# A change to a kernel

A Trainium2 kernel in raw Bass. Each change is traced through the code before it is run; then its result is given, and at the end why.

## The inputs

From the reference program:

~~~python
D_MODEL = 1024
BATCH = 1
SEQ = 512
DEPTH = 1
GRID_W = 64
HEAD_DIM = 64
A_HEADS = D_MODEL // (2 * HEAD_DIM)
A_KV_HEADS = A_HEADS // 4
A_WINDOW = 128
A_BLOCK = 128
B_HEADS = D_MODEL // (2 * HEAD_DIM)
B_KH_MAX = 8
B_KW = 16
D_FF = 4 * D_MODEL
EPS = 1e-6
A_WIDTH = A_HEADS * HEAD_DIM
A_KV_WIDTH = A_KV_HEADS * HEAD_DIM
B_WIDTH = B_HEADS * HEAD_DIM
IN_WIDTH = A_WIDTH + 2 * A_KV_WIDTH + 3 * B_WIDTH + 2 * D_MODEL
DEPTH_2 = 2
N_Q_HEADS = 8
N_KV_HEADS = 2
GQA_GROUP = N_Q_HEADS // N_KV_HEADS
ATTN_WIDTH = N_Q_HEADS * HEAD_DIM
KV_WIDTH = N_KV_HEADS * HEAD_DIM
N_CONV_GROUPS = 8
CONV_WIDTH = N_CONV_GROUPS * HEAD_DIM
MIX_WIDTH = ATTN_WIDTH + CONV_WIDTH
CONV_K = 3
WINDOW = 128
BLOCK = 128
D_FF_2 = 2816
NORM_EPS = 1e-6
Q_END = ATTN_WIDTH
K_END = Q_END + KV_WIDTH
V_END = K_END + KV_WIDTH
CB_END = V_END + CONV_WIDTH
CC_END = CB_END + CONV_WIDTH
CH_END = CC_END + CONV_WIDTH
IN_WIDTH_2 = CH_END
_drawn_inputs = setup_inputs
def setup_inputs(seed=0):
    out = dict(first_inputs(seed))
    for name, value in second_inputs(seed + 1).items():
        if name != "x":
            out[name + "_2"] = value
    return out
def setup_inputs(seed=0):
    import zlib
    import numpy as np
    out = dict(_drawn_inputs(seed))
    spreads = {}
    factors = {'norm_mix': 5.75,
     'b_gate': 21.407,
     'sink': 8.0,
     'rpb': 4.143,
     'attn_sink_2': 3.43,
     'norm_mlp': 6.297}
    for name, (base, spread) in spreads.items():
        noise = np.random.default_rng([zlib.crc32(name.encode()), seed]).standard_normal(out[name].shape)
        drawn = base * np.exp(spread * noise) if base else spread * noise
        out[name] = __import__('jax').numpy.asarray(drawn.astype(out[name].dtype))
    for name, factor in factors.items():
        out[name] = (out[name] * factor).astype(out[name].dtype)
    return out
~~~

## The kernel

This version passes the check below. Parts that the changes do not touch are left out, as marked.

~~~python
from contextlib import ExitStack
import numpy as np
import concourse.bass as bass
from concourse import mybir
F32 = mybir.dt.float32
F32R = mybir.dt.float32r
ALU = mybir.AluOpType
ACT = mybir.ActivationFunctionType
AX_X = mybir.AxisListType.X
P = 128
TOKENS = 512
D_MODEL = 1024
HEAD = 64
HEADS = 8
KV_HEADS = 2
GROUP = HEADS // KV_HEADS
BLOCK = 128
BLOCKS = TOKENS // BLOCK
KT = D_MODEL // P
FF_CHUNK = 8
# ... lines 21 to 26 left out
SCALE = HEAD ** -0.5
# ... lines 28 to 30 left out
GRID_R = TOKENS // GRID_W
# ... lines 32 to 36 left out
REL_PAD = (BLOCK_C - 1 + SPAN_C) * GRID_R
class Semaphore:
    def __init__(self, handle):
        self.handle, self.value = handle, 0
# ... lines 41 to 43 left out
class Queues:
    def __init__(self, engines):
        self.todo = {name: [] for name in engines}
        self.seen = {name: {} for name in engines}
        self.done = {}
    def wait(self, engine, *tokens):
# ... lines 50 to 52 left out
        for semaphore, value in highest.items():
# ... lines 54 to 56 left out
            self.todo[engine].append(lambda e, h=semaphore.handle, v=value: e.wait_ge(h, v))
    def issue(self, engine, make, after=(), signal=True):
        self.wait(engine, *after)
        if not signal:
            self.todo[engine].append(make)
            return None
        token = self.done[engine].next(1)
        self.todo[engine].append(lambda e, h=token[0].handle: make(e).then_inc(h, 1))
        return token
    def dma(self, engine, make, semaphore, after=()):
        self.wait(engine, *after)
        token = semaphore.next(16)
        self.todo[engine].append(lambda e, h=semaphore.handle: make(e).then_inc(h, 16))
        return token
class Ring:
    def __init__(self, buffers):
        self.buffers, self.users, self.at = list(buffers), [()] * len(buffers), -1
    def take(self):
        self.at = (self.at + 1) % len(self.buffers)
        free, self.users[self.at] = self.users[self.at], None
        assert free is not None, "still in use"
        return (self, self.at), self.buffers[self.at], free
def release(slot, *tokens):
    ring, at = slot
    ring.users[at] = tokens
def two_blocks(nc, dram, out):
# ... lines 83 to 85 left out
    with stack:
        def sbuf(name, shape, dt=F32, on=stack):
            return on.enter_context(nc.sbuf_tensor(name, shape, dt))
        def semaphore(name):
            return Semaphore(stack.enter_context(nc.semaphore(name)))
        x = sbuf("x", [P, KT, TOKENS])
        h_hi = sbuf("h_hi", [P, KT, TOKENS], F32R)
        h_lo = sbuf("h_lo", [P, KT, TOKENS], F32R)
        n_units = 3
        w_raw = [sbuf(f"w_raw{i}", [P, UNIT]) for i in range(n_units)]
        w_hi = [sbuf(f"w_hi{i}", [P, UNIT], F32R) for i in range(n_units)]
        w_lo = [sbuf(f"w_lo{i}", [P, UNIT], F32R) for i in range(n_units)]
        rms_inv = sbuf("rms_inv", [P, TOKENS])
        square_sum = sbuf("square_sum", [P, TOKENS])
        temps = Ring([sbuf(f"temp{i}", [P, TOKENS]) for i in range(5)])
        identity = sbuf("identity", [P, P])
        ones = sbuf("ones", [P, P])
        dist_1 = sbuf("dist_1", [P, 3 * BLOCK])
        dist_2 = sbuf("dist_2", [P, 2 * BLOCK])
        eps_col = sbuf("eps_col", [P, 1])
        root_ready = sbuf("root_ready", [P, 1])
        gains = sbuf("gains", [P, 10, KT])
        gain_product = sbuf("gain_product", [P, KT])
        gate_bias = sbuf("gate_bias", [P, 2 * KT])
        sinks = sbuf("sinks", [P, 3, HEADS])
        sinks_8 = sbuf("sinks_8", [P, 3, HEADS])
        conv_w = sbuf("conv_w", [P, LAYERS_2, 4, 3])
        row_max = sbuf("row_max", [P, 2, HEADS])
        neg_max = sbuf("neg_max", [P, 2, HEADS])
        sink_shift = sbuf("sink_shift", [P, 2, HEADS])
        sink_exp = sbuf("sink_exp", [P, 2, HEADS])
        row_sum = sbuf("row_sum", [P, 2, HEADS])
        row_inv = sbuf("row_inv", [P, 2, HEADS])
        def phase(tensors, on):
            return [sbuf(n, s, d, on) for n, s, d in tensors]
        ff_phase, mix1, mix2 = ExitStack(), ExitStack(), ExitStack()
        ff_ring = FF_CHUNK + 2
        with ff_phase:
# ... lines 124 to 130 stand in the diff
                ("probs_1", [P, 3, GROUP, 3 * BLOCK], F32)], mix1)
            with ExitStack() as kv_part:
                kb_hi, kb_lo = phase([("kb_hi", [P, 4, TOKENS], F32R), ("kb_lo", [P, 4, TOKENS], F32R)], kv_part)
                (vb,) = phase([("vb", [P, BLOCKS + 1, HEADS, HEAD], F32)], kv_part)
# ... lines 135 to 141 stand in the diff
            with ExitStack() as part_m:
# ... lines 143 to 150 stand in the diff
                ("probs_2", [P, 3, GROUP, 2 * BLOCK], F32)], mix2)
            cv_hi, cv_lo = phase([("cv_hi", [P, 4, TOKENS], F32R), ("cv_lo", [P, 4, TOKENS], F32R)], mix2)
            conv_c, conv_u, conv_y = phase([("conv_c", [P, TOKENS], F32), ("conv_u", [P, TOKENS + 2], F32),
                                            ("conv_y", [P, TOKENS], F32)], mix2)
        psum = [stack.enter_context(nc.psum_tensor(f"bank{i}", [P, TOKENS], F32)) for i in range(8)]
        dense_banks, score_banks, turn_banks = Ring(psum[0:3]), Ring(psum[3:5]), Ring(psum[5:7])
        value_bank = Ring(psum[7:8])
        for name in engines[:4]:
            q.done[name] = semaphore(f"{name}_done")
        landed = [semaphore(f"weights_landed{i}") for i in range(n_units)]
        consts_landed = [semaphore(f"consts_landed{i}") for i in range(8)]
        x_landed = [semaphore(f"x_landed{i}") for i in range(KT)]
        x_back = [semaphore(f"x_back{i}") for i in range(KT)]
        rel_landed = semaphore("rel_landed")
        rel_stored = semaphore("rel_stored")
        bias_landed = semaphore("bias_landed")
        out_stored = semaphore("out_stored")
        def barrier():
            return [(s, s.value) for s in q.done.values() if s.value]
        def load_const(i, dst, src):
            return q.dma("sync", lambda e: e.dma_start(dst, src), consts_landed[i])
        ones_ready = q.issue("vector", lambda e: e.memset(ones[:, :], 1.0))
        eps_ready = q.issue("vector", lambda e: e.memset(eps_col[:, :], EPS))
        unit_ready = []
        raw_free = [()] * n_units
        split_free = [()] * n_units
        units = plan_units(dram)
        lo_engine = ["vector"]
        fetched = {}
        def fetch_unit(u):
            if u in fetched:
                return fetched[u]
            s, (src, width) = u % n_units, units[u]
            fetched[u] = q.dma("sync", lambda e: e.dma_start(w_raw[s][:, 0:width], src), landed[s], after=raw_free[s])
            return fetched[u]
        gains_in = load_const(0, gains[:, :, :], dram["gains"])
        x_ready = []
        for m in range(KT):
            x_ready.append(q.dma("sync", lambda e, m=m: e.dma_start(x[:, m, :], dram["x"][m * P:(m + 1) * P, :]), x_landed[m]))
            if m < n_units:
                fetch_unit(m)
        identity_in = load_const(3, identity[:, :], dram["identity"])
        dist1_in = load_const(1, dist_1[:, :], dram["dist_1"])
        dist2_in = load_const(2, dist_2[:, :], dram["dist_2"])
        sinks_in = load_const(5, sinks[:, :, :], dram["sinks"].partition_broadcast(P))
        gate_bias_in = load_const(4, gate_bias[:, :], dram["gate_bias"])
        conv_w_in = load_const(6, conv_w[:, :, :, :], dram["conv_w"])
        def split_unit(u):
            s, width = u % n_units, units[u][1]
            raw_here = fetch_unit(u)
            hi = q.issue("scalar", lambda e: e.activation(w_hi[s][:, 0:width], w_raw[s][:, 0:width], ACT.Copy),
                         after=[raw_here, *split_free[s]])
            lo = q.issue(lo_engine[0], lambda e: e.tensor_tensor(w_lo[s][:, 0:width], w_raw[s][:, 0:width],
                                                                 w_hi[s][:, 0:width].bitcast(F32), ALU.subtract),
                         after=[hi, raw_here, *split_free[s]])
            raw_free[s] = (lo,)
            unit_ready.append(lo)
# ... lines 208 to 212 left out
        def later(slots, step):
            start_beside([(slots, step)])
# ... lines 215 to 221 left out
        def dense(k_tiles, columns, act, ready, last_of_unit=True, banks=dense_banks):
            u = current[0]
            slot, bank, bank_free = banks.take()
            q.wait("tensor", unit_ready[u], *bank_free)
            for k in range(k_tiles):
                q.wait("tensor", *ready(k))
                token = k_step(u, bank, k, k_tiles, columns, act)
                if k < k_tiles - 1:
                    next_slot()
            if last_of_unit:
                next_unit(token)
            next_slot()
            return slot, bank, token
        def dense_pair(k_tiles, act, ready):
            u, taken, results = current[0], [dense_banks.take() for _ in range(2)], []
            for ks in (range(k_tiles - 1), (k_tiles - 1,)):
                for n, (_, bank, bank_free) in enumerate(taken):
                    q.wait("tensor", unit_ready[u + n], *bank_free)
                    for k in ks:
                        q.wait("tensor", *ready(k))
# ... lines 242 to 247 left out
        def k_step(u, bank, k, k_tiles, columns, act):
            s, width = u % n_units, units[u][1] // k_tiles
            hi, lo = act(k)
            lhs = slice(k * width + columns, k * width + columns + P)
            for n, (w, a) in enumerate(((w_hi[s], hi), (w_hi[s], lo), (w_lo[s], hi))):
                first, last = k == 0 and n == 0, k == k_tiles - 1 and n == 2
# ... lines 254 to 300 left out
        def dense_h():
            if first_results:
                return first_results.pop(0)
            result = dense(KT, 0, act_h, lambda k: h_ready[k])
            h_read[0] = (result[2],)
            if pending_norm[0]:
                pending_norm[0]()
                pending_norm[0] = None
            return result
        def split_into(value, hi, lo, after, hi_after=(), lo_engine="vector"):
# ... lines 311 to 321 left out
        def square_tile(m, into=square_sum, state="sum", scale=1.0, engine="gpsimd"):
# ... lines 323 to 326 left out
            slot, temp, free = temps.take()
# ... lines 328 to 336 left out
        def sum_partitions(ring, state="sum", source=square_sum):
            slot, bank, free = ring.take()
# ... lines 339 to 342 left out
        def inverse_root(dst, value, scale, bias, after, before=()):
            tslot, temp, tfree = temps.take()
            root = q.issue("scalar", lambda e: e.activation(temp[:, :], value, ACT.Sqrt, bias=bias, scale=scale),
                           after=[*after, eps_ready, *tfree])
            done = q.issue("vector", lambda e: e.reciprocal(dst[:, :], temp[:, :]), after=[root, *before])
# ... lines 348 to 353 left out
        def norm_finish_twice():
            slot1, bank1, summed1 = sum_partitions(value_bank)
            slot2, bank2, summed2 = sum_partitions(turn_banks, "sum_scaled", scaled_square_sum)
            tslot, temp, tfree = temps.take()
            part = q.issue("vector", lambda e: e.tensor_scalar(temp[:, :], bank1[:, :], EPS / D_MODEL, EPS * EPS, ALU.mult, ALU.add),
                           after=[summed1, *tfree])
            value = q.issue("vector", lambda e: e.scalar_tensor_tensor(temp[:, :], bank2[:, :], 1 / D_MODEL, temp[:, :], ALU.mult, ALU.add),
# ... lines 361 to 366 left out
        def scaled(result, dst, view=None, after=()):
            slot, bank, done = result
            src, scale = bank[:, :], rms_inv[:, :]
            if view is not None:
                src, scale, dst = view(src), view(scale), dst.rearrange("p (c r) -> p c r", r=GRID_R)
            token = q.issue("vector", lambda e: e.tensor_tensor(dst, src, scale, ALU.mult),
                            after=[done, rms_state["ready"], *after])
            release(slot, token)
            return token
        def by_column(ap):
            return ap.rearrange("p (r c) -> p c r", r=GRID_R)
        def split_later(slot, value, hi, lo, ready, after):
            hi_done = q.issue("scalar", lambda e: e.activation(hi, value, ACT.Copy), after=after)
            def rest():
                lo_done = q.issue("vector", lambda e: e.tensor_tensor(lo, value, hi.bitcast(F32), ALU.subtract), after=[hi_done, *after])
                ready.append(lo_done)
                release(slot, lo_done)
            later(2, rest)
        def project_split(hi, lo, ready, view=None, after=()):
            result = dense_h()
            slot, temp, free = temps.take()
            z = scaled(result, temp[:, :], view, after=free)
            split_later(slot, temp[:, :], hi, lo, ready, [z, *after])
        def project_v(dst, heads, chunks, view=None, after=()):
            result = dense_h()
            slot, temp, free = temps.take()
            z = scaled(result, temp[:, :], view, after=free)
            ready = []
            def turn(c0):
                part = chunks[c0:c0 + 4]
                bslot, bank, bfree = turn_banks.take()
                q.wait("tensor", z, identity_in, *bfree)
                for n, (start, rows) in enumerate(part):
                    turned = q.issue("tensor", lambda e, n=n, start=start, rows=rows: e.transpose(
                        bank[0:rows, n * P:(n + 1) * P], temp[:, start:start + rows], identity[:, :]),
                        signal=n == len(part) - 1)
                runs = []
                for n, (_, rows) in enumerate(part):
                    if runs and runs[-1][2] == rows:
                        runs[-1][1] = n + 1
                    else:
                        runs.append([n, n + 1, rows])
                for a, b, rows in runs:
                    src = bank[0:rows, a * P:b * P].rearrange("p (c h d) -> p c h d", c=b - a, h=2)
                    d = dst[0:rows, c0 + a:c0 + b, heads[0]:heads[0] + 2, :]
                    copied = q.issue("scalar", lambda e, src=src, d=d: e.activation(d, src, ACT.Copy), after=[turned, *after])
                release(bslot, copied)
                ready.append(copied)
                if c0 + 4 >= len(chunks):
# ... lines 416 to 436 stand in the diff
            def score(self, i, g, n):
                h, (start, count) = 4 * g + n, self.key_range[i]
                if n == 0:
# ... lines 440 to 455 stand in the diff
                    self.softmax(i, g, scored)
            def softmax(self, i, g, scored):
                state, count = self.group[i, g], self.key_range[i][1]
                probs, heads = state["probs"], slice(4 * g, 4 * g + 4)
                top, neg, shift = (a[:, i % 2, heads] for a in (row_max, neg_max, sink_shift))
                done = q.issue("vector", lambda e: e.tensor_reduce(top, probs[:, :, 0:count], AX_X, ALU.max),
                               after=[scored, self.block.get(i - 2)])
                if self.sink is not None:
                    done = q.issue("vector", lambda e: e.tensor_tensor(top, top, sinks_8[:, self.sink, heads], ALU.max),
                                   after=[done, sinks8_ready])
                done = q.issue("vector", lambda e: e.tensor_scalar(neg, top, -self.exp_scale, None, ALU.mult), after=[done])
                if self.sink is not None:
                    shifted = q.issue("vector", lambda e: e.tensor_tensor(shift, sinks[:, self.sink, heads], neg, ALU.add),
                                      after=[done])
                def exponentials():
                    for n in range(GROUP):
                        p, s = probs[:, n, 0:count], self.place(4 * g + n)
                        exps = q.issue("scalar", lambda e, p=p, n=n, s=s: e.activation(
                            p, p, ACT.Exp, bias=neg[:, n:n + 1], scale=self.exp_scale, accum_out=row_sum[:, i % 2, s:s + 1]),
# ... lines 475 to 480 left out
            def turn(self, i, g, c):
                state = self.group[i, g]
                value_chunk, offset, rows = self.chunks[i][c]
                bslot, bank, bfree = turn_banks.take()
                q.wait("tensor", state["exps"], identity_in, *bfree)
                for n in range(GROUP):
                    turned = q.issue("tensor", lambda e, n=n: e.transpose(
                        bank[0:rows, n * P:(n + 1) * P], state["probs"][:, n, offset:offset + rows], identity[:, :]),
                        signal=n == 3)
                slot, dst, free = self.turned_ring.take()
# ... lines 491 to 495 left out
            def multiply(self, i, g, c):
                slot, turned, copied = self.group[i, g][c]
                value_chunk, _, rows = self.chunks[i][c]
                if g == 0 and c == 0:
                    self.value_slot, self.value_bank, free = value_bank.take()
                    q.wait("tensor", *free)
                bank = self.value_bank
                q.wait("tensor", copied, *self.values_ready)
                last_chunk = c == len(self.chunks[i]) - 1
                for n in range(GROUP):
                    h = 4 * g + n
                    cols = slice(HEAD * self.place(h), HEAD * self.place(h) + HEAD)
                    done = q.issue("tensor", lambda e, n=n, h=h, cols=cols: e.matmul(
# ... lines 509 to 511 left out
                if g == 1 and last_chunk:
                    self.normalise(i, done)
            def normalise(self, i, done):
                total, inv, bank = row_sum[:, i % 2, :], row_inv[:, i % 2, :], self.value_bank
                ready = [self.group[i, 0]["exps"], self.group[i, 1]["exps"]]
                if self.sink is not None:
                    ready = [q.issue("vector", lambda e: e.tensor_tensor(total, total, sink_exp[:, i % 2, :], ALU.add), after=ready)]
                inverse = q.issue("vector", lambda e: e.reciprocal(inv, total), after=ready)
                heads = lambda ap: ap.rearrange("p (h d) -> p h d", d=HEAD)
                self.block[i] = q.issue("vector", lambda e: e.tensor_tensor(
                    heads(self.out_q[:, :]), heads(bank[:, :]), inv.unsqueeze(2).broadcast_to([P, HEADS, HEAD]), ALU.mult),
                    after=[inverse, done, self.out_q_read])
                release(self.value_slot, self.block[i])
            def turn_out(self, i):
                bslot, bank, bfree = turn_banks.take()
                q.wait("tensor", self.block[i], identity_in, *bfree)
                for t in range(4):
                    turned = q.issue("tensor", lambda e, t=t: e.transpose(
                        bank[:, t * P:(t + 1) * P], self.out_q[:, t * P:(t + 1) * P], identity[:, :]), signal=t == 3)
# ... lines 531 to 537 stand in the diff
                    release(bslot, lo_done)
                    self.out_ready.append(lo_done)
                later(1, rest)
            def steps(self, first, period, delay):
                steps = []
                for i in range(BLOCKS):
                    for g in range(2):
                        at = first + period * (2 * i + g)
                        steps += [(at + n, lambda i=i, g=g, n=n: self.score(i, g, n)) for n in range(GROUP)]
                        chunks = range(len(self.chunks[i]))
                        steps += [(at + delay + 2 * c, lambda i=i, g=g, c=c: self.turn(i, g, c)) for c in chunks]
                        steps += [(at + delay + 3 + 2 * c, lambda i=i, g=g, c=c: self.multiply(i, g, c)) for c in chunks]
                    steps.append((at + delay + 2 * len(chunks) + 5, lambda i=i: self.turn_out(i)))
                return steps
        def alibi(dist, first_offset):
            def add_bias(i, h, scores, dst, after):
                n = scores.shape[1]
                lo = first_offset if i == 0 else 0
                slope = 2.0 ** -(h + 1)
                return q.issue("vector", lambda e: e.scalar_tensor_tensor(dst, dist[:, lo:lo + n], -slope / SCALE, scores, ALU.mult, ALU.add),
                               after=[*after, dist1_in, dist2_in])
            return add_bias
        window_1 = [(max(0, i - 1) * BLOCK, (min(BLOCKS, i + 2) - max(0, i - 1)) * BLOCK) for i in range(BLOCKS)]
# ... lines 561 to 568 stand in the diff
        value_chunks_b = [(0, half_block)] + [(j * BLOCK - half_block, BLOCK) for j in range(1, BLOCKS)] + \
                         [(TOKENS - half_block, half_block)]
        chunks_b = []
        for i in range(BLOCKS):
            a, b = value_chunks_b[i], value_chunks_b[i + 1]
            chunks_b.append([(i, 0, a[1]), (i + 1, a[1], b[1])])
        dense_first()
        sinks8_ready = q.issue("vector", lambda e: e.tensor_scalar(sinks_8[:, :, :], sinks[:, :, :], 1 / SCALE, None, ALU.mult),
                               after=[sinks_in])
        rel_rows = 8 * HEADS
        rel_in_slot, rel_in, rel_in_free = temps.take()
        for r in range(GRID_R):
            rel_here = q.dma("gpsimd", lambda e, r=r: e.dma_start(
                rel_in[r * HEADS:(r + 1) * HEADS, 0:GRID_R * REL_C].rearrange("h (a b) -> h a b", a=GRID_R),
                dram["rpb"][:, GRID_R - 1 - r:2 * GRID_R - 1 - r, :]), rel_landed, after=rel_in_free if r == 0 else ())
        rel_out_slot, rel_out, rel_out_free = temps.take()
# ... lines 585 to 588 left out
            rel_in[0:rel_rows, 0:GRID_R * REL_C].rearrange("p (r d) -> p d r", r=GRID_R)), after=[rel_here, cleared])
        rel_kept = q.dma("sync", lambda e: e.dma_start(dram["rel_scratch"], rel_out[0:rel_rows, 0:REL_PAD]), rel_stored, after=[spread])
        release(rel_in_slot, spread)
        release(rel_out_slot, rel_kept)
        for c in range(BLOCK_C):
            off = (BLOCK_C - 1 - c) * GRID_R
            bias_here = q.dma("gpsimd", lambda e, c=c, off=off: e.dma_start(
                rel_bias[c * GRID_R:(c + 1) * GRID_R, :, :],
# ... lines 597 to 616 stand in the diff
        for t in range(4):
            ready, turns = project_v(vb, (2 * t, 2 * t + 1), value_chunks_b, view=by_column)
            attn_b.values_tokens.append(ready)
            start_beside([(6 + 2 * n, turn) for n, turn in enumerate(turns)])
            project_split(kb_hi[:, t, :], kb_lo[:, t, :], attn_b.inputs_ready, view=by_column)
        for t in range(4):
            project_split(qb_hi[:, t, :], qb_lo[:, t, :], attn_b.inputs_ready, view=by_column)
        finish_beside()
        after_a = barrier()
        attn_b.values_ready = [t for ready in attn_b.values_tokens for t in ready]
        attn_b.probs_ring.users = attn_a.probs_ring.users
        attn_b.turned_ring.users = attn_a.turned_ring.users
        attn_b.out_q_read = attn_a.out_q_read
        attn_b.block = {-2: attn_a.block[BLOCKS - 2], -1: attn_a.block[BLOCKS - 1]}
# ... lines 631 to 652 left out
        def add_rel_bias(i, h, scores, dst, after):
            n = scores.shape[1]
            token = q.issue("vector", lambda e: e.scalar_tensor_tensor(dst, scores, SCALE, masked_bias[:, h, 0:n], ALU.mult, ALU.add),
# ... lines 656 to 660 left out
        attn_b.add_bias = add_rel_bias
        def act_y(hi, lo):
            return lambda k: (hi[:, k, :], lo[:, k, :])
        merged_ready = [()] * KT
        gate_state = {}
        def gate_job(m, n, bias_col, buffer, after):
            result = dense_h()
            slot, temp, free = temps.take()
            z = scaled(result, temp[:, :], after=free)
            token = q.issue("scalar", lambda e: e.activation(buffer[:, n, :], temp[:, :], ACT.Sigmoid, bias=gate_bias[:, bias_col:bias_col + 1]),
                            after=[z, gate_bias_in, *after, *gate_state.get(n, ())])
# ... lines 672 to 678 stand in the diff
            gate_state[n] = (token,)
            merged_ready[m] = (token,)
        barrier_x = [rms_state["sum"]] + [t for m in range(KT) for t in h_ready[m]]
        mask_bias(0, 0)
        mask_bias(0, 1)
        start_beside(attn_b.steps(first=5, period=10,  delay=11))
        for m in range(0, KT, 2):
# ... lines 686 to 692 left out
        def merge_b(m, n):
            slot, bank, done = dense(4, n * P, act_y(qb_hi, qb_lo), lambda k: attn_b.out_ready, last_of_unit=n == 1)
            tslot, temp, tfree = temps.take()
            grid = lambda ap: ap.rearrange("p (r c) -> p r c", r=GRID_R)
            part = q.issue("vector", lambda e: e.tensor_tensor(
# ... lines 698 to 701 left out
            total = q.issue("vector", lambda e: e.tensor_tensor(temp[:, :], temp[:, :], x[:, m, :], ALU.add), after=[part, *merged_ready[m]])
# ... lines 703 to 711 left out
        def residual(m, result, factor, add_to_norm):
            slot, bank, done = result
# ... lines 714 to 717 left out
        def out_projection(act, ready, gain, factor=1.0):
# ... lines 719 to 722 left out
        def mlp(n_tiles, hidden_tile, after, factor, norm):
# ... lines 724 to 730 left out
            for c, size in enumerate(sizes):
# ... lines 732 to 741 left out
                for m in range(KT):
                    result = results.pop(0) if results else dense(size, 0, lambda k: tiles[k][1], lambda k: tiles[k][2])
# ... lines 744 to 748 left out
        def relu_squared(hi, lo, free):
            result = dense_h()
            slot, bank, done = result
# ... lines 752 to 761 left out
        def swiglu(hi, lo, free):
            gate = dense_h()
            s1, temp, f1 = temps.take()
# ... lines 765 to 798 left out
        def output_norm_tile(m):
            if m < KT - 1:
                square_tile(m)
            else:
                slot, temp, free = temps.take()
                last_squares[:] = [slot, temp, q.issue("scalar", lambda e: e.activation(temp[:, :], x[:, m, :], ACT.Square),
                                                       after=[*x_written[m], *free])]
            if m < with_gain:
                x_written[m] = (q.issue("scalar", lambda e: e.activation(x[:, m, :], x[:, m, :], ACT.Copy, scale=gains[:, 9, m:m + 1]),
                                        after=[*x_written[m], *h_ready[m], rms_state["sum"]]),)
            if m == KT - 2:
                q.issue("scalar", lambda e: e.activation(root_ready[:, :], eps_col[:, :], ACT.Sqrt), after=[eps_ready], signal=False)
        def output_norm_finish():
            bslot, bank, free = value_bank.take()
            sources = ((square_sum, rms_state["sum"]), (last_squares[1], last_squares[2]))
            for n, (source, ready) in enumerate(sources):
                summed = q.issue("tensor", lambda e, n=n, source=source: e.matmul(
                    bank[:, :], ones[:, :], source[:, :], start=n == 0, stop=n == 1), after=[ready, ones_ready, *free], signal=n == 1)
            release(last_squares[0], summed)
            root, done = inverse_root(rms_inv, bank[:, :], 1 / D_MODEL, eps_col[:, :], [summed], [rms_state["ready"]])
            release(bslot, root)
            return [done, summed]
        for layer in range(LAYERS_2):
            base = 3 + 3 * layer
            if layer > 0:
                pending_norm[0] = norm_finish
# ... lines 825 to 834 stand in the diff
            cat_ready = []
            def conv_c_job():
                conv["c"] = [scaled(dense_h(), conv_c[:, :], after=conv["c"])]
            def conv_h_job(f, layer=layer):
                slot, temp, free = temps.take()
                hz = scaled(dense_h(), temp[:, :], after=free)
                u = q.issue("gpsimd", lambda e: e.tensor_tensor(conv_u[:, 2:TOKENS + 2], temp[:, :], conv_c[:, :], ALU.mult),
                            after=[hz, *conv["c"], *conv["u"]])
                release(slot, u)
                conv["c"] = [u]
                w = lambda k: conv_w[:, layer, f, k:k + 1]
                def own_token():
                    conv["y"] = [q.issue("scalar", lambda e: e.activation(conv_y[:, :], conv_u[:, 2:TOKENS + 2], ACT.Copy, scale=w(2)),
                                         after=[u, padded, conv_w_in, *conv["y"]])]
                def earlier_tokens():
                    for k in (1, 0):
                        conv["y"] = [q.issue("vector", lambda e, k=k: e.scalar_tensor_tensor(
                            conv_y[:, :], conv_u[:, k:k + TOKENS], w(k), conv_y[:, :], ALU.mult, ALU.add), after=[*conv["y"], u, padded])]
                    conv["u"] = list(conv["y"])
                later(3, own_token)
                later(5, earlier_tokens)
            def conv_b_job(f, start=start):
                slot, temp, free = temps.take()
                bz = scaled(dense_h(), temp[:, :], after=free)
                o = q.issue("gpsimd", lambda e: e.tensor_tensor(temp[:, :], temp[:, :], conv_y[:, :], ALU.mult), after=[bz, *conv["y"]])
                conv["y"] = [o]
                cat_ready.append([])
                later(3, lambda: split_later(slot, temp[:, :], cv_hi[:, f, :], cv_lo[:, f, :], cat_ready[f], [o, *start]))
            lo_engine[0] = "gpsimd"
            start_beside(attn.steps(first=5, period=10, delay=11 ))
            for f in range(4):
                conv_c_job()
                conv_h_job(f)
                conv_b_job(f)
# ... lines 869 to 875 stand in the diff
            mlp(FF2_TILES, swiglu, barrier(), 0.5, output_norm_tile if last else lambda m: norm_tile(m, base + 3))
        scale_ready[:] = output_norm_finish()
        stores = []
        for m in sorted(range(KT), key=lambda m: 2 * m if m < with_gain else m - with_gain):
            if m < with_gain:
                x_written[m] = (q.issue("gpsimd", lambda e, m=m: e.tensor_tensor(x[:, m, :], x[:, m, :], rms_inv[:, :], ALU.mult),
                                        after=[*x_written[m], *scale_ready]),)
            else:
                final_norm(m, 9, rms_inv)
            stores.append(q.dma("sync", lambda e, m=m: e.dma_start(out[m * P:(m + 1) * P, :], x[:, m, :]), out_stored, after=x_written[m]))
# ... lines 886 to 895 left out
def plan_units(dram):
# ... lines 897 to 899 left out
    def down(w, chunk, size):
        for m in range(KT):
            src = w[m, :, chunk * FF_CHUNK:chunk * FF_CHUNK + size, :].rearrange("p k n -> p (k n)")
            units.append((src, size * P))
    def mlp(ups, w_down, n_tiles):
        n_chunks = -(-n_tiles // FF_CHUNK)
        done = 0
        for c in range(n_chunks):
# ... lines 908 to 912 left out
            done = until
# ... lines 914 to 923 left out
    for layer in range(LAYERS_2):
# ... lines 925 to 944 left out
def kernel(**inputs):
# ... lines 946 to 950 left out
    kv = KV_HEADS * HEAD
# ... lines 952 to 967 left out
    for layer in range(LAYERS_2):
        gains += [a[n][layer] for n in ("ffn1_norm_2", "mix_norm_2", "ffn2_norm_2")]
    gains.append(a["final_norm_2"])
    dist_1, dist_2 = distances()
# ... lines 972 to 992 left out
    dram = {name: nc.dram_tensor(f"{name}_dram", v.shape, mybir.dt.from_np(v.dtype), kind="ExternalInput").ap()
            for name, v in arrays.items()}
    dram["rel_scratch"] = nc.dram_tensor("rel_scratch_dram", (GRID_R * HEADS, REL_PAD), F32, kind="Internal").ap()
    out = nc.dram_tensor("out_dram", (D_MODEL, TOKENS), F32, kind="ExternalOutput").ap()
    two_blocks(nc, dram, out)
    result = run_bass_kernel_spmd(nc, [{f"{name}_dram": v for name, v in arrays.items()}], core_ids=[0])
    return np.ascontiguousarray(result.results[0]["out_dram"].T)[None]
~~~

## The check

Each version is built for the chip and then run in the instruction-level simulator with its race detector on. The run must end, and the outputs must be finite and agree with the reference within bounds. A version can fail by a data race, a semaphore race, a deadlock, NaN or inf, wrong values, a read of memory that it has not written, or a refusal by the build. The simulator fills memory that was never written with NaN and refuses most reads of bytes that still belong to an earlier tile. The race detector takes semaphore waits and drains, with what follows from them, as order. Queue order serves between TensorE's matmuls and transposes, except in the row-tile case below; on another engine it does not order a compute instruction's write after an earlier compute instruction's read, whatever the distance. It also counts as data races, when nothing orders them, two engines on one PSUM bank and 32-partition quadrant, reads included; two matmuls from different row tiles of one tiling mode into one bank and quadrant; and two Pool instructions in which different Q7 cores both read or both write the same 16 partitions, the cores being counted from each operand's start partition. A wait on an engine's compute instruction covers its earlier compute instructions. Most reads of SBUF or PSUM bytes last written under another tensor's name are refused, padding included.

## Change 1, to the kernel above

~~~diff
--- before.py
+++ after.py
@@ -124,7 +124,7 @@
             act_hi, act_lo = phase([("act_hi", [P, ff_ring, TOKENS], F32R), ("act_lo", [P, ff_ring, TOKENS], F32R)], ff_phase)
             scaled_square_sum, rms_first = phase([("scaled_square_sum", [P, TOKENS], F32), ("rms_first", [P, TOKENS], F32)], ff_phase)
         with mix1:
-            qa_hi, qa_lo = phase([("qa_hi", [P, 4, TOKENS], F32R), ("qa_lo", [P, 4, TOKENS], F32R)], mix1)
+            (qa,) = phase([("qa", [P, HEADS, TOKENS], F32R)], mix1)
             qb_hi, qb_lo = phase([("qb_hi", [P, 4, TOKENS], F32R), ("qb_lo", [P, 4, TOKENS], F32R)], mix1)
             probs_t1, out_q1, probs_1 = phase([
                 ("probs_t1", [P, 2, TOKENS], F32), ("out_q1", [P, TOKENS], F32),
@@ -135,7 +135,7 @@
                 rel_bias, masked_bias = phase([("rel_bias", [P, HEADS, 2 * BLOCK], F32),
                                                ("masked_bias", [P, HEADS, 2 * BLOCK], F32)], kv_part)
                 with ExitStack() as part_a:
-                    ka_hi, ka_lo, va = phase([("ka_hi", [P, TOKENS], F32R), ("ka_lo", [P, TOKENS], F32R),
+                    ka_hi, ka_lo, va = phase([("ka_hi", [P, KV_HEADS, TOKENS], F32R), ("ka_lo", [P, TOKENS], F32R),
                                               ("va", [P, BLOCKS, KV_HEADS, HEAD], F32)], part_a)
                 with ExitStack() as part_b:
                     (gates,) = phase([("gates", [P, 2, TOKENS], F32)], part_b)
@@ -143,8 +143,8 @@
                 mg_hi, mg_lo, gates_b = phase([("mg_hi", [P, KT, TOKENS], F32R), ("mg_lo", [P, KT, TOKENS], F32R),
                                                ("gates_b", [P, 2, TOKENS], F32)], part_m)
         with mix2:
-            q2_hi, q2_lo = phase([("q2_hi", [P, 4, TOKENS], F32R), ("q2_lo", [P, 4, TOKENS], F32R)], mix2)
-            k2_hi, k2_lo, v2 = phase([("k2_hi", [P, TOKENS], F32R), ("k2_lo", [P, TOKENS], F32R),
+            (q2,) = phase([("q2", [P, HEADS, TOKENS], F32R)], mix2)
+            k2_hi, k2_lo, v2 = phase([("k2_hi", [P, KV_HEADS, TOKENS], F32R), ("k2_lo", [P, TOKENS], F32R),
                                       ("v2", [P, BLOCKS, KV_HEADS, HEAD], F32)], mix2)
             probs_t2, out_q2, probs_2 = phase([
                 ("probs_t2", [P, 2, TOKENS], F32), ("out_q2", [P, TOKENS], F32),
@@ -416,21 +416,18 @@
                     release(slot, turned)
             return ready, [lambda c0=c0: turn(c0) for c0 in range(0, len(chunks), 4)]
         class Attention:
-            def __init__(self, queries, keys, values, probs, turned, out_q, key_range, chunks, tile, half, key_tile, value_head,
+            def __init__(self, products, y_hi, y_lo, values, probs, turned, out_q, key_range, chunks, place, value_head,
                          add_bias, exp_scale, sink):
-                self.q_hi, self.q_lo = queries
-                self.k_hi, self.k_lo = keys
+                self.products, self.y_hi, self.y_lo, self.place = products, y_hi, y_lo, place
                 self.values, self.turned, self.out_q = values, turned, out_q
                 self.key_range, self.chunks = key_range, chunks
-                self.tile, self.half, self.key_tile, self.value_head = tile, half, key_tile, value_head
+                self.value_head = value_head
                 self.add_bias, self.exp_scale, self.sink = add_bias, exp_scale, sink
                 self.probs_ring = Ring([probs[:, n] for n in range(3)])
                 self.turned_ring = Ring([turned[:, n] for n in range(2)])
                 self.inputs_ready, self.values_ready, self.out_ready = [], [], []
                 self.group, self.block = {}, {}
                 self.out_q_read = None
-            def place(self, h):
-                return 2 * self.tile(h) + self.half(h)
             def by_place(self, stats, i, g):
                 first, step = self.place(4 * g), self.place(4 * g + 1) - self.place(4 * g)
                 return stats[:, i % 2, first:first + 3 * step + 1:step]
@@ -440,16 +437,14 @@
                     slot, probs, free = self.probs_ring.take()
                     self.group[i, g] = {"slot": slot, "probs": probs, "free": free}
                 state = self.group[i, g]
-                rows = slice(HEAD * self.half(h), HEAD * self.half(h) + HEAD)
                 cols = slice(i * BLOCK, (i + 1) * BLOCK)
-                t, kt = self.tile(h), self.key_tile(h)
                 slot, bank, free = score_banks.take()
                 q.wait("tensor", *free, *self.inputs_ready)
-                pairs = ((self.q_hi, self.k_hi), (self.q_hi, self.k_lo), (self.q_lo, self.k_hi))
-                for m, (qs, ks) in enumerate(pairs):
-                    done = q.issue("tensor", lambda e, qs=qs, ks=ks, m=m: e.matmul(
-                        bank[:, 0:count], qs[rows, t, cols], kt(ks)[rows, start:start + count], start=m == 0, stop=m == 2),
-                        signal=m == 2)
+                pairs = self.products(h)
+                for m, (queries, keys) in enumerate(pairs):
+                    last = m == len(pairs) - 1
+                    done = q.issue("tensor", lambda e, queries=queries, keys=keys, m=m, last=last: e.matmul(
+                        bank[:, 0:count], queries[:, cols], keys[:, start:start + count], start=m == 0, stop=last), signal=last)
                 scored = self.add_bias(i, h, bank[:, 0:count], state["probs"][:, n, 0:count], [done, *state["free"]])
                 release(slot, scored)
                 if n == GROUP - 1:
@@ -531,7 +526,7 @@
                 self.out_q_read = turned
                 cols = slice(i * BLOCK, (i + 1) * BLOCK)
                 src = bank[:, :].rearrange("p (t n) -> p t n", t=4)
-                hi, lo = self.q_hi[:, :, cols], self.q_lo[:, :, cols]
+                hi, lo = self.y_hi[:, :, cols], self.y_lo[:, :, cols]
                 hi_done = q.issue("scalar", lambda e: e.activation(hi, src, ACT.Copy), after=[turned])
                 def rest():
                     lo_done = q.issue("vector", lambda e: e.tensor_tensor(lo, src, hi.bitcast(F32), ALU.subtract), after=[hi_done])
@@ -561,8 +556,26 @@
         chunks_1 = [[(s // BLOCK + c, c * BLOCK, BLOCK) for c in range(n // BLOCK)] for s, n in window_1]
         window_2 = [(max(0, i - 1) * BLOCK, (i + 1 - max(0, i - 1)) * BLOCK) for i in range(BLOCKS)]
         chunks_2 = [[(s // BLOCK + c, c * BLOCK, BLOCK) for c in range(n // BLOCK)] for s, n in window_2]
-        gqa = dict(tile=lambda h: h % GROUP, half=lambda h: h // GROUP, key_tile=lambda h: (lambda k: k),
-                   value_head=lambda h: h // GROUP, exp_scale=SCALE)
+        def half(n):
+            return slice(HEAD * n, HEAD * n + HEAD)
+        def gqa_parts(queries, k_hi, k_lo):
+            return dict(products=lambda h: ((queries[:, h, :], k_hi[:, h // GROUP, :]),
+                                            (queries[half(h // GROUP), h, :], k_lo[half(h // GROUP), :])),
+                        y_hi=queries[:, 0:4, :], y_lo=queries[:, 4:8, :],
+                        place=lambda h: 2 * (h % GROUP) + h // GROUP, value_head=lambda h: h // GROUP, exp_scale=SCALE)
+        def project_stacked(copy_hi, lo_of, ready, after):
+            result = dense_h()
+            slot, temp, free = temps.take()
+            z = scaled(result, temp[:, :], after=free)
+            for n, hi in copy_hi:
+                hi_done = q.issue("scalar", lambda e, n=n, hi=hi: e.activation(hi, temp[half(n), :], ACT.Copy), after=[z, *after])
+            def rest():
+                for n, hi, lo in lo_of:
+                    lo_done = q.issue("vector", lambda e, n=n, hi=hi, lo=lo: e.tensor_tensor(
+                        lo, temp[half(n), :], hi.bitcast(F32), ALU.subtract), after=[hi_done, *after])
+                ready.append(lo_done)
+                release(slot, lo_done)
+            later(2, rest)
         half_block = BLOCK // 2
         window_b = [(0, BLOCK + half_block)] + [(i * BLOCK - half_block, 2 * BLOCK) for i in (1, 2)] + \
                    [((BLOCKS - 1) * BLOCK - half_block, BLOCK + half_block)]
@@ -597,20 +610,25 @@
                 dram["rel_scratch"].rearrange("(r h) x -> r h x", h=HEADS)[:, :, off:off + 2 * BLOCK]),
                 bias_landed, after=[rel_kept])
         chunks_v = [(j * BLOCK, BLOCK) for j in range(BLOCKS)]
-        def qkv_gqa(q_hi, q_lo, k_hi, k_lo, v, after=(), after_v=6):
+        def qkv_gqa(queries, k_hi, k_lo, v, after=(), after_v=6):
             ready = []
-            project_split(k_hi[:, :], k_lo[:, :], ready, after=after)
+            project_stacked([(kv, k_hi[half(to), kv, :]) for kv in range(KV_HEADS) for to in range(2)],
+                            [(kv, k_hi[half(kv), kv, :], k_lo[half(kv), :]) for kv in range(KV_HEADS)], ready, after)
             v_ready, turns = project_v(v, (0, 1), chunks_v, after=after)
             start_beside([(after_v + n, turn) for n, turn in enumerate(turns)])
             for t in range(4):
-                project_split(q_hi[:, t, :], q_lo[:, t, :], ready, after=after)
+                tile = [queries[:, t, :], queries[:, GROUP + t, :]]
+                project_stacked([(n, tile[n][half(n), :]) for n in range(2)],
+                                [(n, tile[n][half(n), :], tile[n][half(1 - n), :]) for n in range(2)], ready, after)
             return ready, v_ready
-        attn_a = Attention((qa_hi, qa_lo), (ka_hi, ka_lo), va, probs_1, probs_t1, out_q1, window_1, chunks_1,
-                           add_bias=alibi(dist_1, BLOCK), sink=0, **gqa)
-        attn_a.inputs_ready, attn_a.values_ready = qkv_gqa(qa_hi, qa_lo, ka_hi, ka_lo, va, after_v=1)
-        attn_b = Attention((qb_hi, qb_lo), (kb_hi, kb_lo), vb, probs_1, probs_t1, out_q1, window_b, chunks_b,
-                           tile=lambda h: h // 2, half=lambda h: h % 2, key_tile=lambda h: (lambda k: k[:, h // 2, :]),
-                           value_head=lambda h: h, add_bias=None, exp_scale=1.0, sink=None)
+        attn_a = Attention(values=va, probs=probs_1, turned=probs_t1, out_q=out_q1, key_range=window_1, chunks=chunks_1,
+                           add_bias=alibi(dist_1, BLOCK), sink=0, **gqa_parts(qa, ka_hi, ka_lo))
+        attn_a.inputs_ready, attn_a.values_ready = qkv_gqa(qa, ka_hi, ka_lo, va, after_v=1)
+        attn_b = Attention(products=lambda h: [(qs[half(h % 2), h // 2, :], ks[half(h % 2), h // 2, :])
+                                               for qs, ks in ((qb_hi, kb_hi), (qb_hi, kb_lo), (qb_lo, kb_hi))],
+                           y_hi=qb_hi, y_lo=qb_lo, values=vb, probs=probs_1, turned=probs_t1, out_q=out_q1,
+                           key_range=window_b, chunks=chunks_b, place=lambda h: h, value_head=lambda h: h,
+                           add_bias=None, exp_scale=1.0, sink=None)
         attn_b.values_tokens = []
         lo_engine[0] = "gpsimd"
         start_beside(attn_a.steps(first=5, period=10, delay=11 ))
@@ -672,7 +690,7 @@
             release(slot, token)
             gate_state[n] = (token,)
         def merge_a(m, n):
-            slot, bank, done = dense(4, n * P, act_y(qa_hi, qa_lo), lambda k: attn_a.out_ready, last_of_unit=n == 1)
+            slot, bank, done = dense(4, n * P, act_y(attn_a.y_hi, attn_a.y_lo), lambda k: attn_a.out_ready, last_of_unit=n == 1)
             token = q.issue("vector", lambda e: e.tensor_tensor(x[:, m, :], bank[:, :], gates[:, n, :], ALU.mult),
                             after=[done, *gate_state[n], *barrier_x])
             release(slot, token)
@@ -825,10 +843,10 @@
             mlp(FF2_TILES, swiglu, () if layer == 0 else barrier(), 0.5, lambda m: norm_tile(m, base + 1))
             start = barrier()
             padded = q.issue("vector", lambda e: e.memset(conv_u[:, 0:2], 0.0), after=start)
-            attn = Attention((q2_hi, q2_lo), (k2_hi, k2_lo), v2, probs_2, probs_t2, out_q2, window_2, chunks_2,
-                             add_bias=alibi(dist_2, BLOCK), sink=1 + layer, **gqa)
+            attn = Attention(values=v2, probs=probs_2, turned=probs_t2, out_q=out_q2, key_range=window_2, chunks=chunks_2,
+                             add_bias=alibi(dist_2, BLOCK), sink=1 + layer, **gqa_parts(q2, k2_hi, k2_lo))
             pending_norm[0] = norm_finish
-            attn.inputs_ready, attn.values_ready = qkv_gqa(q2_hi, q2_lo, k2_hi, k2_lo, v2, after=start)
+            attn.inputs_ready, attn.values_ready = qkv_gqa(q2, k2_hi, k2_lo, v2, after=start)
             attn.probs_ring.users = [tuple(start)] * 3
             attn.turned_ring.users = [tuple(start)] * 2
             conv = {"c": start, "u": [padded], "y": start}
@@ -869,7 +887,7 @@
             finish_beside()
             lo_engine[0] = "vector"
             cat = [(cv_hi[:, f, :], cv_lo[:, f, :], cat_ready[f]) for f in range(4)]
-            cat[3:3] = [(q2_hi[:, t, :], q2_lo[:, t, :], attn.out_ready) for t in range(4)]
+            cat[3:3] = [(attn.y_hi[:, t, :], attn.y_lo[:, t, :], attn.out_ready) for t in range(4)]
             out_projection(lambda k: cat[k][:2], lambda k: cat[k][2], base + 2)
             pending_norm[0] = norm_finish
             last = layer == LAYERS_2 - 1
~~~

### Trace

1. The diff, hunk by hunk.
 - Hunk 1 (mix1): `qa_hi`, `qa_lo` of [P, 4, TOKENS] become one `qa` of [P, HEADS, TOKENS].
 - Hunk 2 (part_a): `ka_hi` goes from [P, TOKENS] to [P, KV_HEADS, TOKENS].
 - Hunk 3 (mix2): `q2` and `k2_hi` likewise.
 - Hunk 4: `Attention` takes `products`, `y_hi`, `y_lo`, `place`.
 - Hunk 5 (`score`): matmuls into the score banks (psum 3 and 4) come from `self.products(h)`.
 - Hunk 6 (`turn_out`): writes `y_hi`, `y_lo`.
 - Hunk 7: new `half`, `gqa_parts`, `project_stacked`, which uses one temp slot.
 - Hunk 8: `qkv_gqa` and both constructors for the first block.
 - Hunks 9, 10, 11: `merge_a`, the second block's constructor and `cat` use the new names.

2. Query layout. `tile = [queries[:, t, :], queries[:, GROUP + t, :]]`. For t=0, n=0, hi goes to rows 0–63 of slot 0 and lo to rows 64–127 of slot 0. For n=1, hi goes to rows 64–127 of slot 4 and lo to rows 0–63 of slot 4. At t=3 the slots are 3 and 7. Every row of all 8 slots is therefore written under the new name.

3. Keys. The copy list is (kv, to) = (0,0), (0,1), (1,0), (1,1): `temp[half(kv), :]` goes to both halves of `k_hi[:, kv, :]`. `k_lo[half(kv), :]` gets the remainder. Head h=5 then computes `queries[:, 5, :]` against `k_hi[:, 1, :]`, which is q_lo·k_hi (rows 0–63) plus q_hi·k_hi (rows 64–127). The second product takes rows 64–127 of slot 5 with `k_lo[64:128]`, giving q_hi·k_lo. The three old terms are present, each once. Head 0 does the same from the other half.

4. Does a matmul with 128 rows followed by one with 64 rows into one bank race? They use different tiling modes, and the check names row tiles of one mode. The next head in that bank waits for `scored` through `release(slot, scored)`. The accumulation flags are `start=m == 0` and `stop=last`, with two products for GQA and three for `attn_b`. That closes it.

5. Are the new operands legal? ScalarE copies 64 partitions from start 0 to start 64 or back. The VectorE subtraction reads `temp[half(n), :]` and `hi`, both starting at partition 64n, so its two SBUF inputs share a quadrant and only the output starts elsewhere. The Trainium skill's page on VectorE ties its hang to two SBUF inputs in different quadrants, which does not arise. Matmul operands within each product start at the same partition: 0 with 0, or 64 with 64.

6. Order inside `project_stacked`: are the earlier copies covered by the last `hi_done` alone? A wait on a ScalarE instruction covers its earlier ones. Each `lo` waits for `hi_done`, which waited for `z`, so VectorE's read of temp is ordered behind its own write. The last `lo_done` covers the first and releases the slot. Scores wait for `*self.inputs_ready`, the same list object that `later(2, rest)` fills, with the delay that `split_later` had.

7. Does `turn_out` destroy queries still needed? `y_hi[:, :, cols]` is `queries[:, 0:4, cols]` and `y_lo` is `queries[:, 4:8, cols]`. For i=0, columns 0–127 of all eight slots are read by the scores of g=0 and g=1 of block 0. `self.block[i]` follows the multiply at `g == 1 and last_chunk`, which follows the exponentials of both groups. `hi_done` waits for `turned`, and `lo_done` waits for `hi_done`. Block i+1 reads other columns. At i=3 nothing follows.

8. Places: GQA keeps 2·(h%4)+h//4. For `attn_b`, 2·(h//2)+h%2 equals h, so `place=lambda h: h` agrees. The omitted lines 475–480, 491–495 and 509–511 may name old attributes; nothing printed shows that.

9. Space. `qa` is 8·512·4 = 16384 bytes, the sum of the old pair. `ka_hi` grows from 2048 to 4096 bytes per partition. Where is the peak? `part_a` is nested in `kv_part`, in `mix1`, on the open base stack, so all four are live together.

10. The base stack per partition, in bytes.
 - `x`, `h_hi`, `h_lo`: 3·16384 = 49152.
 - Nine weight buffers of UNIT words. UNIT's line is left out, but `dense(KT, 0, ...)` indexes `k * width + columns + P` up to 8·128 = 1024, so each is at least 4096: 36864, running total 86016.
 - `rms_inv`, `square_sum`: 4096, giving 90112. Five temps: 10240, giving 100352.
 - `identity`, `ones`: 1024. `dist_1`: 1536. `dist_2`: 1024. Total 103936.
 - Columns and small tables: 8 + 320 + 32 + 64 + 96 + 96, giving 104552. `conv_w` with two layers: 96. Six softmax tables of 64: 384. Total 105032, before any padding.

11. mix1: `qa` 16384, `qb_hi` and `qb_lo` 16384, `probs_t1` 4096, `out_q1` 2048, `probs_1` 3·4·384·4 = 18432. That is 57344, total 162376. kv_part: `kb_hi`, `kb_lo` 16384, `vb` 5·8·64·4 = 10240, `rel_bias` and `masked_bias` 16384. That is 43008, total 205384.

12. part_a. Before the change, 2048 + 2048 + 2048 = 6144, peak 211528. After it, 4096 + 2048 + 2048 = 8192, peak 213576. The Trainium skill's SBUF page gives 224 KiB active less 16 KiB of DMA-descriptor scratch, about 208 KiB, which is 212992 bytes. The old peak leaves 1464 bytes; the new one exceeds it by 584. Could something in the sum be smaller? UNIT was taken at its minimum and alignment was ignored, so the total can only rise. The old total agrees with a kernel that builds.

13. Other phases. `gates` needs 4096 in place of part_a and fits. part_m needs 36864 above 162376. mix2 grows by 2048 from roughly 60 KiB above 105032, and the feed-forward phase holds about 44 KiB. Only part_a overflows.

14. Weighing. The arithmetic, ordering and operand placement of the stacked products hold in the printed lines. The one fault met is the allocation of part_a, where `va` ends 584 bytes past 208 KiB. It would be met while the tensors are being allocated, before any instruction runs and on every schedule. The remaining doubt is the exact usable limit, which the skill states as approximate. The forecast is that the build refuses the kernel for lack of SBUF space.

Verdict before the run: the build refuses it (chance of passing: 16 in 100).

### Result

The version was refused by the build.

~~~text
AssertionError: ran out of SBUF while allocating tensor va (dt.float32[128, 4, 2, 64]); need 2048B, have 1248B (base=228096, top=229344)
  line 1015, in kernel: two_blocks(nc, dram, out)
  line 138, in two_blocks: ka_hi, ka_lo, va = phase([("ka_hi", [P, KV_HEADS, TOKENS], F32R), ("ka_lo", [P, TOKENS], F32R),
  line 120, in phase: return [sbuf(n, s, d, on) for n, s, d in tensors]
  line 88, in sbuf: return on.enter_context(nc.sbuf_tensor(name, shape, dt))
~~~

## Trying a fix

Steps 12 and 14 found this overflow. The message names `va` in `part_a`: it needs 2048 bytes with 1248 left, so 800 more bytes per partition must be freed, against the 584 estimated. `dist_2`, 1024 bytes and idle until `mix2`, can supply them.

~~~diff
--- before.py
+++ after.py
@@ -102,5 +102,4 @@
         ones = sbuf("ones", [P, P])
         dist_1 = sbuf("dist_1", [P, 3 * BLOCK])
-        dist_2 = sbuf("dist_2", [P, 2 * BLOCK])
         eps_col = sbuf("eps_col", [P, 1])
         root_ready = sbuf("root_ready", [P, 1])
@@ -153,4 +152,5 @@
             conv_c, conv_u, conv_y = phase([("conv_c", [P, TOKENS], F32), ("conv_u", [P, TOKENS + 2], F32),
                                             ("conv_y", [P, TOKENS], F32)], mix2)
+            (dist_2,) = phase([("dist_2", [P, 2 * BLOCK], F32)], mix2)
         psum = [stack.enter_context(nc.psum_tensor(f"bank{i}", [P, TOKENS], F32)) for i in range(8)]
         dense_banks, score_banks, turn_banks = Ring(psum[0:3]), Ring(psum[3:5]), Ring(psum[5:7])
@@ -192,5 +192,5 @@
         identity_in = load_const(3, identity[:, :], dram["identity"])
         dist1_in = load_const(1, dist_1[:, :], dram["dist_1"])
-        dist2_in = load_const(2, dist_2[:, :], dram["dist_2"])
+        dist2_in = None
         sinks_in = load_const(5, sinks[:, :, :], dram["sinks"].partition_broadcast(P))
         gate_bias_in = load_const(4, gate_bias[:, :], dram["gate_bias"])
@@ -844,4 +844,5 @@
             start = barrier()
             padded = q.issue("vector", lambda e: e.memset(conv_u[:, 0:2], 0.0), after=start)
+            dist2_in = q.dma("sync", lambda e: e.dma_start(dist_2[:, :], dram["dist_2"]), consts_landed[2], after=start)
             attn = Attention(values=v2, probs=probs_2, turned=probs_t2, out_q=out_q2, key_range=window_2, chunks=chunks_2,
                              add_bias=alibi(dist_2, BLOCK), sink=1 + layer, **gqa_parts(q2, k2_hi, k2_lo))
~~~

The base loses 1024 bytes, so `va` should find 2272 and leave 224. `mix2` has ample room. Each layer reloads `dist_2` after `start`, which orders the load and its semaphore increment behind earlier users and waits, and `alibi` waits for the new token. `attn_a` passes None, as `self.block.get(i - 2)` already does. The remaining risks are a hidden use of `dist_2` or of removed attributes, and the stacked products running for the first time. Chance of passing: 81 in 100.

The patched version passed the check.

The patch cures the fault for the check: the build accepts the kernel and the values pass; it was not run on a chip. The whole change is kept. Given up are the early load and the `sync` queue's freedom to issue the weight fetches queued behind each reload before `start` is reached. The second layer's reload looks unneeded, as `dist_2` lies above `ff_phase`; no run tested that. Passing None safely rested on the left-out lines of `wait`.

## Why change 1 failed

The deciding rule is the allocator's: every tensor open at one depth must fit under its top together. That top comes from the message; the Trainium skill's SBUF page gives only about 208 KiB usable. Before the change the same scopes ended 1248 bytes below the top, and that reserve protected them. The change adds 2048 bytes there, all from `ka_hi`.

On a chip. The build refuses this version, so no program exists and nothing reaches a chip.

The trace in hindsight. Step 12 decided it, on the sums of steps 10 and 11. Its margins are false: "the new one exceeds it by 584" should be 800, and "The old peak leaves 1464 bytes" should be 1248. Both differ by 216: 184 bytes that the sum omits beyond the 16 KiB scratch, and a top 32 bytes below 224 KiB. Step 14 repeats the 584.

Step 5's "only the output starts elsewhere" holds for the queries; `k_lo[half(kv), :]` starts with its inputs.

Step 10 rested on left-out lines for UNIT and the layer count. The message's base, 16568 above the trace's 211528, leaves no room for a larger UNIT. The doubt about the exact limit is settled, and the patched version's pass bears out steps 2 to 8 as far as the check reaches.

To carry over. When a change enlarges a tensor on the allocation stack, add up in bytes every tensor live with it at the fullest depth, base stack included. Compare the growth with the reserve there, allowing for padding when the margin is under a few KiB.
